# A change to a kernel

A Trainium2 kernel in Tile. Each change is traced through the code before it is run; then its result is given, and at the end why.

## The inputs

From the reference program:

~~~python
D_MODEL = 1024
BATCH = 1
SEQ = 256
DEPTH = 2
N_MIXERS = 2
N_META = 16
D_FF = 2816
CONV_WIDTH = 3
HEAD_DIM = 64
V_DIM = 2 * HEAD_DIM
N_HEADS = D_MODEL // (2 * HEAD_DIM)
ROT_DIM = HEAD_DIM // 4
ROPE_THETA = 500000.0
Q_BLOCK = 128
FRONT_PAD = Q_BLOCK - N_META
N_CONV_LAYERS = (DEPTH + N_MIXERS - 1) // N_MIXERS
N_ATTN_LAYERS = DEPTH // N_MIXERS
NORM_EPS = 1e-6
SUBLN_EPS = 1e-5
NEG_INF = -1e30
HGRN_HEADS = 4
HGRN_KEY = 128
HGRN_VAL = 128
HGRN_KW = HGRN_HEADS * HGRN_KEY
HGRN_VW = HGRN_HEADS * HGRN_VAL
HGRN_CHUNK = 64
POOL_WINDOWS = (2, 4, 8, 16)
POOL_GROUP = 128
POOL_WIDTH = POOL_GROUP * len(POOL_WINDOWS)
FOX_HEADS = 16
FOX_HEAD_DIM = 64
FOX_WIDTH = FOX_HEADS * FOX_HEAD_DIM
FOX_BLOCK = 128
EVEN_IN = 2 * HGRN_KW + 2 * HGRN_VW + 2 * POOL_WIDTH
EVEN_MIX = HGRN_VW + POOL_WIDTH
ODD_IN = 4 * FOX_WIDTH + FOX_HEADS
N_EVEN = (DEPTH + 1) // 2
N_ODD = DEPTH // 2
EPS = 1e-6
_drawn_inputs = setup_inputs
def setup_inputs(seed=0):
    out = dict(first_inputs(seed))
    for name, value in second_inputs(seed + 1).items():
        if name != "x":
            out[name + "_2"] = value
    return out
def setup_inputs(seed=0):
    import zlib
    import numpy as np
    out = dict(_drawn_inputs(seed))
    spreads = {}
    factors = {'attn_subln_g': 4.893,
     'ln_ffn2': 3.231,
     'norm_g_2': 5.641,
     'ada_b_2': 5.787,
     'hgrn_lb_2': 8.0,
     'hgrn_onorm_g_2': 8.0,
     'pool_scale_2': 8.0,
     'fox_b_f_2': 4.202,
     'fox_qnorm_g_2': 8.0,
     'fox_knorm_g_2': 8.0}
    for name, (base, spread) in spreads.items():
        noise = np.random.default_rng([zlib.crc32(name.encode()), seed]).standard_normal(out[name].shape)
        drawn = base * np.exp(spread * noise) if base else spread * noise
        out[name] = __import__('jax').numpy.asarray(drawn.astype(out[name].dtype))
    for name, factor in factors.items():
        out[name] = (out[name] * factor).astype(out[name].dtype)
    return out
~~~

## The kernel

This version passes the check below. Parts that the changes do not touch are left out, as marked.

~~~python
import math
from collections import deque
from contextlib import ExitStack
import numpy as np
import concourse.bass as bass
import concourse.tile as tile
from concourse import mybir
F32 = mybir.dt.float32
F32R = mybir.dt.float32r
BF16 = mybir.dt.bfloat16
U32 = mybir.dt.uint32
AF = mybir.ActivationFunctionType
# ... lines 13 to 15 left out
P = 128
D = 1024
KT = D // P
NMETA = 16
T = 272
TX = 256
DFF = 2816
FT = DFF // P
SUB = 16
UNIT = 8
NCHUNK = 201
NUNIT = 401
# ... lines 28 to 34 stand in the diff
WINDOWS = (2, 4, 8, 16)
class Cols:
    def __init__(self):
        self.at, self.n = {}, 0
    def add(self, name, n):
        self.at[name] = (self.n, self.n + n)
        self.n += n
CV = Cols()
for _i in range(2):
    for _w in ("ffn1", "mix", "ffn2"):
# ... lines 45 to 53 left out
for _l in range(3):
    CV.add(f"lb{_l}", 4)
# ... lines 56 to 100 left out
class Weights:
    def __init__(self, nc, pool, src):
        self.nc, self.pool, self.src = nc, pool, src
# ... lines 104 to 121 left out
    def part(self, u):
        w = UNIT * P
        return self.chunk(u // 2)[:, (u % 2) * w : (u % 2 + 1) * w]
# ... lines 125 to 138 left out
    def half(self, a):
# ... lines 140 to 147 left out
    def take(self, key):
        i = len(self.plan)
        self.plan.append(key)
        u, s = divmod(i, UNIT)
        if s == 0 and u > 0:
            self.split(u + NH - 2, u + NL - 2)
        return self.h[u][:, s * P : (s + 1) * P], self.l[u][:, s * P : (s + 1) * P]
def build(tc, nc, ap, stop=99):
    V, A, G, PE, S = nc.vector, nc.scalar, nc.gpsimd, nc.tensor, nc.sync
    mult, add, sub = ALU.mult, ALU.add, ALU.subtract
    def stt(out, a, s, b, op0, op1, **k):
        V.scalar_tensor_tensor(out=out, in0=a, scalar=s, in1=b, op0=op0, op1=op1, **k)
    def tt(e, out, a, b, op):
        e.tensor_tensor(out=out, in0=a, in1=b, op=op)
    def ts(e, out, a, s1, op0, s2=None, op1=None):
        if op1 is None:
            e.tensor_scalar(out=out, in0=a, scalar1=s1, scalar2=None, op0=op0)
        else:
            e.tensor_scalar(out=out, in0=a, scalar1=s1, scalar2=s2, op0=op0, op1=op1)
    sets = {AF.Silu: "silu_and_others", AF.Sigmoid: "sigmoid_and_others", AF.Exp: "natural_log_exp_and_others", AF.Ln: "natural_log_exp_and_others", ARS: "abs_reciprocal_sqrt_and_small"}
# ... lines 168 to 172 left out
    def act(out, a, f, **k):
        table(f)
        A.activation(out=out, in_=a, func=f, **k)
    glob = tc.tile_pool(name="glob", bufs=1)
    psp = tc.tile_pool(name="psum", bufs=4, space=bass.MemoryType.PSUM)
    with glob as gp, psp as ps, tc.tile_pool(name="tmp", bufs=2) as tp, tc.manual_schedule():
        def acc(tag="acc"):
            return ps.tile([P, 512], F32, tag=tag, name=tag)
        block1 = ExitStack()
        bp = block1.enter_context(tc.tile_pool(name="block1", bufs=1))
        def tmp(tag, n=T, dt=F32, bufs=2, pool=None):
            return (pool or tp).tile([P, n], dt, tag=tag, name=tag, bufs=bufs)
        cv = gp.tile([P, CV.n], F32, name="cv")
# ... lines 186 to 197 stand in the diff
        S.dma_start(out=cv[:, :lam0], in_=ap["cvec"][:, :lam0])
        hk = lambda a, b: S.dma_start(out=H[:, a:b], in_=ap["xT"][:, a:b])
        table(ARS)
        hk(0, 1)
        W.load((4, 4, 8), between=[lambda: hk(1, 2), lambda: hk(2, 4), lambda: hk(4, 6)])
        W.load((8, 8), between=[lambda: hk(6, 8)])
        W.load()
        def cvc(name, j=0, n=1):
            a = CV.at[name][0] + j
            return cv[:, a : a + n]
        def ctc(name, a=0, n=None):
            lo, hi = CT.at[name]
            return ct[:, lo + a : (hi if n is None else lo + a + n)]
        ones, ident = ctc("ones"), ctc("ident")
        V.memset(ones, 1.0)
        sm = gp.tile([P, 16], F32, name="sm")
# ... lines 214 to 220 stand in the diff
        mod = gp.tile([P, 2, 24], F32, name="mod")
        idle = gp.tile([P, 256], BF16, name="idle")
        G.memset(idle, 0.0)
        def warm(n):
            if n:
                p = acc("m")
                for _ in range(n):
                    PE.matmul(p[:, :256], idle[:, :P], idle, start=True, stop=True)
        def mm3(out, w, a, b, start, stop):
            PE.matmul(out, w[0], a, start=start, stop=False)
            PE.matmul(out, w[0], b, start=False, stop=False)
            PE.matmul(out, w[1], a, start=False, stop=stop)
        def ada(dp):
            cond = dp.tile([P, D], F32, name="cond")
# ... lines 235 to 237 left out
            steps = [(l, j) for l in range(2) for j in range(24)]
            raws = {}
            def load(i):
                if i < len(steps):
                    raws[i] = dp.tile([P, D], F32, tag="aw", name="aw", bufs=2)
                    S.dma_start(out=raws[i], in_=ap["ada"][steps[i]])
# ... lines 244 to 260 left out
        lb, oml = lbt[:, 4], lbt[:, 5]
        def mixer_constants():
# ... lines 263 to 269 left out
            rows = [cvc(f"lb{i}", 0, 4) for i in range(3)]
            tt(V, lbt[:, 0], rows[0], rows[1], ALU.max)
            tt(V, lbt[:, 0], lbt[:, 0], rows[2], ALU.max)
            for i in range(3):
                tt(V, lbt[:, 1 + i], rows[i], lbt[:, 0], sub)
            act(lam[:, 0:2], lam[:, 0:2], AF.Exp)
            act(lbt[:, 1:4], lbt[:, 1:4], AF.Exp)
            tt(V, lam[:, 2:3], lam[:, 1:2], lam[:, 0:1], sub)
            ts(V, lam[:, 2:3], lam[:, 2:3], -LAMBDA_INIT, add)
# ... lines 279 to 282 left out
            ts(V, lbt[:, 5], lbt[:, 4], -1.0, mult, 1.0, add)
        def root(out, src, dim, epscol, direct):
            if direct:
                act(out, src, ARS, scale=1.0 / dim, bias=epscol)
            else:
                act(out, src, AF.Ln, scale=1.0 / dim, bias=epscol)
                act(out, out, AF.Exp, scale=-0.5)
        def rstd_stages(src, n, dim, eps, epscol, tag="r", newton=V, pool=None, direct=False):
            w = max(n, T)
            s, r0, v = (tmp(f"rs{i}", w, pool=pool, bufs=1 if pool else 2)[:, :n] for i in range(3))
            r = tmp(tag, w, pool=pool)[:, :n]
            root(r0, src, dim, epscol, direct)
            ts(V, s, src, 1.0 / dim, mult, eps, add)
            yield
            if newton is V:
                tt(V, v, r0, r0, mult)
# ... lines 299 to 305 stand in the diff
            return r
        def rstd(*a, **k):
            g = rstd_stages(*a, **k)
            while True:
# ... lines 310 to 313 left out
        class Stats:
            def __init__(self, n):
                self.n, self.k, self.last = n, 0, None
                self.sacc = tmp("sacc")[:, :n]
            def add(self, src, last=False):
                if self.k == 0:
                    act(self.sacc, src, AF.Square)
                else:
                    sq = tmp("sq", bufs=3)[:, : self.n]
                    act(sq, src, AF.Square)
                    if last:
                        self.last = sq
                    else:
                        tt(G, self.sacc, self.sacc, sq, add)
                self.k += 1
            def sums(self):
                pm = acc("m")[:, : self.n]
                PE.matmul(pm, ones, self.sacc, start=True, stop=self.last is None)
                if self.last is not None:
                    PE.matmul(pm, ones, self.last, start=False, stop=True)
                return pm
# ... lines 335 to 343 stand in the diff
            if first:
                fg, hg, x0 = (tmp(t, pool=bp)[:, :n] for t in ("f1", "f2", "f3"))
                ts(G, fg, fs[:, 0, tok], gpre[:, 0:1], mult, -16.0, mult)
                ts(G, hg, H[:, 0, tok], gpre[:, 0:1], mult)
            if st is not None:
                warm(WARM_SUMS)
                src = st.sums()
                warm(WARM_NORM)
# ... lines 352 to 366 stand in the diff
                if st is not None:
                    t = tmp("bt", bufs=3)[:, :n]
                    stt(t, fs[:, k, tok], -16.0, r, mult, mult)
                    tt(V, h, h, t, add)
                return h
            def low(k):
                if first and k == 0:
# ... lines 374 to 380 stand in the diff
                if not last:
                    act(xh[:, k, dst], h, AF.Copy, scale=gpre[:, k : k + 1])
                if prologue:
                    low(k)
                    if k < 2:
                        W.half(k)
                    elif k % 2 == 0:
                        W.split(k // 2, k // 2)
# ... lines 389 to 398 stand in the diff
        def pre_rstd(pre, n, direct=False):
            return rstd(pre.sums(), n, D, 1e-6, eps6, tag="rpre", direct=direct)
        active = []
        def slot():
# ... lines 403 to 405 left out
        def dense(keys, rhs, n, tag="acc"):
            p = acc(tag)[:, :n]
            for k, key in enumerate(keys):
                a, b = rhs(k)
                mm3(p, W.take(key), a, b, k == 0, k == len(keys) - 1)
# ... lines 411 to 432 stand in the diff
        def xrhs(tok):
            return lambda k: (xh[:, k, tok], xl[:, k, tok])
        def ready_rhs(oh, ol, ready):
            def rhs(k):
                while k not in ready:
# ... lines 438 to 440 left out
        side = deque()
        def side_step():
            if side:
                try:
# ... lines 445 to 457 stand in the diff
                    s = tmp("f2", pool=bp)[:, :n]
                    act(s, t1, AF.Silu)
                    tt(G, s, s, r, mult)
                    state[j] = (s, pu)
                def part2(j):
                    s, pu = state.pop(j)
                    hid = tmp("f3", pool=bp)[:, :n]
# ... lines 465 to 484 stand in the diff
                st = Stats(n)
                for m in range(KT):
                    if m == 1 and between:
                        between()
                        table(ARS)
                    p = dense([(f"{name}_w_down", i, k, m) for k in range(FT)], lambda k: (hh[:, k], hl[:, k]), n)
                    if m == KT - 1:
                        W.ahead()
                    post_tile(st, p, m, tok, gpost)
                    if m < KT - 1:
                        side_step()
                return st
        def out_proj(wname, rhs, n, finish, order=None, mid=None, ahead=True, tags=("acc",) * 4):
            keys = lambda m: [(wname, 0, k, m) for k in range(KT)]
            for m, p in enumerate(dense_group([keys(m) for m in range(4)], rhs, n, order, tags)):
                finish(m, p)
            for m in range(4, KT):
                p = dense(keys(m), rhs, n)
                if m == KT - 2 and mid:
                    table(mid)
                if m == KT - 1 and ahead:
                    W.ahead()
                finish(m, p)
        def conv(pre):
            tok = slice(0, T)
            with tc.tile_pool(name="conv", bufs=1) as cp:
# ... lines 511 to 514 left out
                x = xrhs(tok)
                keys = lambda part, j: [("conv_w_in", 0, k, part * KT + j) for k in range(KT)]
                def evac(j, pb, pc, px):
                    t1 = tmp("f1", pool=bp)
                    tt(V, t1, pc, r, mult)
                    t2 = tmp("f2", pool=bp)
# ... lines 521 to 523 left out
                    br = tmp("f3", pool=bp)
                    tt(V, br, pb, r, mult)
                    yield
                    y = tmp("cy", pool=cp)
                    ts(V, y, u[:, 2:], cvc("convw2", j), mult)
                    stt(y, u[:, 1 : T + 1], cvc("convw1", j), y, mult, add)
                    stt(y, u[:, 0:T], cvc("convw0", j), y, mult, add)
                    m = tmp("cm", pool=cp)
# ... lines 532 to 534 left out
                    act(oh[:, j], m, AF.Copy)
                    yield
                    tt(V, ol[:, j], m, oh[:, j].bitcast(F32), sub)
                def start(*a):
# ... lines 539 to 556 stand in the diff
                return st
        def diff_attention(pre):
            full, tok = slice(0, T), slice(NMETA, T)
            with tc.tile_pool(name="attn", bufs=1) as cp:
# ... lines 561 to 577 left out
                def rope(t, tk, n, tag, e=G, halves=None):
                    sh = tmp("sh", pool=cp)[:, :n]
# ... lines 580 to 591 left out
                def values(h, v):
# ... lines 593 to 596 left out
                    pv = acc("m")
# ... lines 598 to 610 left out
                def head(h, q0):
# ... lines 612 to 624 left out
                    for tl in range(2):
                        for c in range(2):
                            nk = 144 + 128 * tl
# ... lines 628 to 652 left out
                    pa, pb = acc("m"), acc("m")
# ... lines 654 to 657 left out
                    at = cp.tile([P, 3 * P], F32, tag="at", name="at", bufs=3)
# ... lines 659 to 669 left out
                    sq = cp.tile([P, TX], F32, tag="osq", name="osq", bufs=1)
                    act(sq, po, AF.Square)
# ... lines 672 to 674 left out
                    pn = acc("m")[:, :TX]
                    PE.matmul(pn, ones, sq, start=True, stop=True)
                    if fast:
                        rn = rstd(pn, TX, P, 1e-5, eps5)
                    else:
                        rn = rstd(pn, TX, P, 1e-5, eps5, newton=G)
# ... lines 681 to 683 left out
                    stt(o, o, sg, rn, mult, mult)
# ... lines 685 to 687 left out
                    tt(V, ol[:, h], o, oh[:, h].bitcast(F32), sub)
                    ready.add(h)
                ready = set()
                x = xrhs(full)
                xq = xrhs(tok)
                keys = lambda part, j: [("attn_w_qkv", 0, k, part * KT + j) for k in range(KT)]
                def value(h, p):
# ... lines 695 to 706 stand in the diff
                active.append(head(0, q0))
                active.append(key(1, k1))
                value(0, pv)
                slot()
                active.append(head(1, q1))
                for h in range(2, KT):
                    active.append(key(h, raw(dense(keys(1, h), x, T), T, "k")))
                    slot()
                    q1 = raw(dense(keys(0, h), xq, TX), TX, "q")
                    slot()
                    active.append(head(h, q1))
                    if h < KT - 3:
                        pv = dense(keys(2, h - 1), x, T)
                        value(h - 1, pv)
                for h in range(KT - 3 - 1, KT):
                    pv = dense(keys(2, h), x, T)
                    slot()
                    value(h, pv)
                st = Stats(TX)
                out_proj("attn_w_o", ready_rhs(oh, ol, ready), TX, lambda m, p: post_tile(st, p, m, tok, cvc("mix11", 0, KT)), mid=ARS, tags=("acc", "acc", "acc", "m"))
                assert not active
                return st
        tok2, cols2, N2 = slice(NMETA, T), slice(2, 2 + TX), 2 + TX
        x2 = lambda k: (xh[:, k, :N2], xl[:, k, :N2])
# ... lines 731 to 744 left out
        def evac(p, r, use):
# ... lines 746 to 751 left out
            active.append(g)
        def even_mixer(pre):
            with tc.tile_pool(name="even", bufs=1) as cp:
                evp[0] = cp
                inner = ExitStack()
                hp = inner.enter_context(tc.tile_pool(name="hgrn", bufs=1))
                new = lambda name, *shape, dt=F32, **k: cp.tile([P, *shape], dt, name=name, **k)
                newh = lambda name, *shape, dt=F32, **k: hp.tile([P, *shape], dt, name=name, **k)
                lev = newh("lev", len(LEVELS), P)
                cnt = new("cnt", 4, TX)
                pw = new("pw", 4, P)
                a, b = CT2.at["lev"]
                S.dma_start(out=lev, in_=ap["ctab2"][:, a:b])
                a, b = CT2.at["cnt"]
                S.dma_start(out=cnt, in_=ap["ctab2"][:, a:b])
                S.dma_start(out=pw, in_=ap["poolw"])
                both = new("eo", 32 + 2 * KT * TX, dt=F32R)[:, 32:].rearrange("p (s k t) -> p s k t", s=2, t=TX)
# ... lines 769 to 775 stand in the diff
                pads = [new(f"pad{i}", 16 + TX) for i in range(4)]
                for t in pads:
# ... lines 778 to 783 stand in the diff
                flat = lambda t: t.rearrange("p h t -> p (h t)")
                done = {"diagonal": 0, "q": 0, "levels": 0, "v": 0, "norms": 0}
                silu, raw = set(), []
                def split_o(k, o):
                    act(oh[:, k], o, AF.Copy)
                    yield
                    tt(V, ol[:, k], o, oh[:, k].bitcast(F32), sub)
                    ready.add(k)
                def pooled(j, pads, e):
                    yield
                    w, a = 1, 0
                    while w < WINDOWS[j]:
# ... lines 796 to 798 left out
                    t = new("pl", TX, tag="pl", bufs=3)
                    tt(e, t, pads[a][:, 16:], cnt[:, j], mult)
                    tt(e, t, t, pads[0][:, 16:], sub)
                    for _ in range(4):
                        yield
                    while (5, j) not in silu:
                        yield
                    pp = acc("m")[:, :TX]
                    PE.matmul(pp, pw[:, j], t, start=True, stop=True)
                    yield
                    stt(t, pp, cvc("pscale", j), sgb[:, j], mult, mult)
                    yield
                    yield from split_o(4 + j, t)
                cumf = flat(cum)
                todo = (1, 2, 4, 8, 16, 32, 64, 128)
# ... lines 814 to 831 stand in the diff
                            active.append(diagonal())
                        yield
                    while done["levels"] < len(todo) or done["v"] < 4:
                        yield
                    inner.close()
                    hp2 = inner.enter_context(tc.tile_pool(name="hgrn_out", bufs=1))
                    for h in (0, 2):
# ... lines 839 to 879 stand in the diff
                            PE.matmul(p[:, h * P : (h + 1) * P], x[:, h, :P], x[:, h, P:], start=True, stop=True)
                        act(pc.rearrange("p h t -> p (h t)"), p, AF.Copy)
                    else:
                        while not done["diagonal"]:
                            yield
                        mask = lev[:, LEVELS.index(m)].bitcast(U32).unsqueeze(1).to_broadcast([P, 4, P])
                        for hh in range(2):
                            if hh:
                                yield
                            out, pv = scores(hh, x, x)
                            V.copy_predicated(out, mask, pv)
                    done["levels"] += 1
                def scores(hh, a, b):
                    p = acc("m")
                    for i in range(4):
                        h, s = 2 * hh + i // 2, slice(i % 2 * P, (i % 2 + 1) * P)
                        PE.matmul(p[:, i * P : (i + 1) * P], a[:, h, s], b[:, h, s], start=True, stop=True)
                    return pm[:, 2 * hh : 2 * hh + 2].rearrange("p h c t -> p (h c) t"), p.rearrange("p (i t) -> p i t", t=P)
                def diagonal():
                    while done["q"] < 4:
# ... lines 900 to 910 stand in the diff
                        PE.transpose(pt[:, c * P : (c + 1) * P], it[:, c * P : (c + 1) * P], ident)
                    act(vt[:, h].rearrange("p c t -> p (c t)"), pt[:, :TX], AF.Copy)
                    done["v"] += 1
                def gating():
                    while raw:
                        part, h = raw.pop(0)
                        t = (sga if part == 3 else sgb)[:, h]
                        act(t, t, AF.Silu)
                        silu.add((part, h))
                        yield
                def heads(h0, hp2):
                    po = acc("m")
                    for i in range(2):
                        h, c = h0 + i, i * TX
                        PE.matmul(po[:, c : c + P], vt[:, h, 0], pm[:, h, 0], start=True, stop=True)
                        PE.matmul(po[:, c + P : c + TX], vt[:, h, 0], pc[:, h], start=True, stop=False)
                        PE.matmul(po[:, c + P : c + TX], vt[:, h, 1], pm[:, h, 1], start=False, stop=True)
                    sq = hp2.tile([P, 2 * TX], F32, tag="hsq", name="hsq", bufs=2)
                    act(sq, po, AF.Square)
# ... lines 930 to 932 left out
                    pn = acc("m")
                    PE.matmul(pn, ones, sq, start=True, stop=True)
# ... lines 935 to 937 left out
                    done["norms"] += 1
                    if h0:
                        active.append(gating())
# ... lines 941 to 946 left out
                    for i in range(2):
                        h, v = h0 + i, o[:, i * TX : (i + 1) * TX]
                        stt(v, v, cvc("onorm", h), rn[:, i * TX : (i + 1) * TX], mult, mult)
                    while (3, h0 + 1) not in silu:
# ... lines 951 to 958 left out
                    for i in range(2):
                        yield from split_o(h0 + i, o[:, i * TX : (i + 1) * TX])
                def use(part, h, t, cc):
                    if part == 0:
# ... lines 963 to 969 stand in the diff
                        act(pads[h % 2][0][:, 16:], t, AF.Identity, bias=cc)
                        active.append(pooled(h, pads[h % 2], G))
                    else:
# ... lines 973 to 992 stand in the diff
                def finish(m, p):
                    table(AF.Ln)
                    h = H[:, m, tok2]
                    stt(h, p, mod[:, 0, 2 * KT + m : 2 * KT + m + 1], h, mult, add)
                    if stop > 6:
                        g = A2[:, 1, m : m + 1]
                        if m:
                            low(m - 1)
                        act(xh[:, m, cols2], h, AF.Copy, scale=g)
                        pre.add(h)
                        if m == KT - 1:
                            low(m)
                out_proj("even_w_out_2", ready_rhs(oh, ol, ready), TX, finish, ahead=False, tags=("acc", "acc", "acc", "m"))
                assert not active
                inner.close()
                return pre
        def odd_mixer(pre):
            with tc.tile_pool(name="odd", bufs=1) as cp:
# ... lines 1011 to 1066 left out
                done = [0, 0]
# ... lines 1068 to 1078 left out
                def pair(j, qk, sq):
                    last = j == KT - 1
# ... lines 1081 to 1156 left out
                keys = lambda j: [("odd_w_in_2", 0, k, j) for k in range(KT)]
                first = dense_group([keys(32)] + [keys(24 + j) for j in range(3)], x2, N2, tags=("acc", "acc", "acc", "m"))
# ... lines 1159 to 1170 left out
                def value(j):
                    def use(t, cc):
                        v = new("fv", TX, tag="fv", bufs=2)
                        act(v, t, AF.Identity, bias=cc)
                        active.append(values(j, v))
                    evac(dense(keys(2 * KT + j), x2, N2), r, use)
                    slot()
                for j in range(KT):
                    qk = new("qk", 2, TX, tag="qk", bufs=3)
                    sq = new("fsq", 2, TX, tag="fsq", bufs=2)
                    def use(t, cc, part, qk=qk, sq=sq):
                        act(sq[:, part], t, AF.Square, bias=cc)
                        act(qk[:, part], t, AF.Identity, bias=cc)
                    for part in range(2):
                        evac(dense(keys(part * KT + j), x2, N2), r, lambda t, cc, part=part, use=use: use(t, cc, part))
                        slot()
                    active.append(pair(j, qk, sq))
# ... lines 1188 to 1190 left out
                def finish(m, p):
                    h = H[:, m, tok2]
                    stt(h, p, mod[:, 1, 2 * KT + m : 2 * KT + m + 1], h, mult, add)
                    S.dma_start(out=ap["out"][:, m], in_=h)
                out_proj("odd_w_out_2", ready_rhs(oh, ol, ready), TX, finish)
                assert not active
# ... lines 1197 to 1232 stand in the diff
            side_step()
        block1.close()
        if stop > 5:
            pre = even_mixer(pre)
        if stop > 6:
            odd_mixer(pre)
        else:
            S.dma_start(out=ap["out"], in_=H[:, :, NMETA:])
    return W.plan
def pack_inputs(x):
# ... lines 1243 to 1245 left out
    def put(name, v):
        a, b = CV.at[name]
        cvec[: v.shape[0], a:b] = v
    for i in range(2):
        for w in ("ffn1", "mix", "ffn2"):
# ... lines 1251 to 1315 left out
~~~

## The check

Each version is built for the chip and then run in the instruction-level simulator with its race detector on. The run must end, and the outputs must be finite and agree with the reference within bounds. A version can fail by a data race, a semaphore race, a deadlock, NaN or inf, wrong values, a read of memory that it has not written, or a refusal by the build. The simulator fills memory that was never written with NaN and refuses most reads of bytes that still belong to an earlier tile. Tile gives a tile its slot at its first write; tiles of one tag take their slots in the order in which the code first writes them, while other ready work may be reordered; a deadlock over slots is found when the kernel is built.

## Change 1, to the kernel above

~~~diff
--- before.py
+++ after.py
@@ -28,7 +28,7 @@
 NH = 6
 NL = 5
 ROW = 320
-AT = {"x1": 16, "h1": 0, "xc": 16, "x2": 12, "h2": 4, "x3": 20, "h3": 48, "xa": 16, "x4": 0, "h4": 0, "xe": 16, "xo": 16}
+XCOL, HCOL = 16, 0
 WARM_SUMS, WARM_NORM, WARM_START = 4, 14, 24
 LAMBDA_INIT = 0.8 - 0.6 * math.exp(-0.3)
 LEVELS = (1, 2, 4, 8, 16, 32, 64)
@@ -186,12 +186,9 @@
         ct = gp.tile([P, CT.n], F32, name="ct")
         H = gp.tile([P, KT, T], F32, name="H")
         xparts = [gp.tile([P, KT * ROW], F32R, name=n) for n in ("xh", "xl")]
-        xh = xl = None
         def rows(t, a, n):
             return t.rearrange("p (k t) -> p k t", t=ROW)[:, :, a : a + n]
-        def place_x(a):
-            nonlocal xh, xl
-            xh, xl = (rows(t, a, T) for t in xparts)
+        xh, xl = (rows(t, XCOL, T) for t in xparts)
         fs = bp.tile([P, KT, T], F32, name="fs")
         W = Weights(nc, gp, ap["wst"])
         lam0 = CV.at["lam"][0]
@@ -214,7 +211,8 @@
         V.memset(sm[:, 0:1], 1e-6)
         V.memset(sm[:, 1:2], 1e-5)
         V.memset(sm[:, 2:3], D * 1e-6)
-        eps6, eps5, epsD = (sm[:, i : i + 1] for i in range(3))
+        V.memset(sm[:, 3:4], 2.0**-120)
+        eps6, eps5, epsD, least = (sm[:, i : i + 1] for i in range(4)); half_eps = sm[:, 4:5]; V.memset(half_eps, 0.0)
         half = gp.tile([P, 4 * KT], F32, name="half")
         for n, (i, w) in enumerate(((0, "ffn1"), (0, "ffn2"), (1, "ffn1"), (1, "ffn2"))):
             ts(V, half[:, n * KT : (n + 1) * KT], cvc(f"{w}{i}1", 0, KT), 0.5, mult)
@@ -299,7 +297,7 @@
                 stt(v, v, -0.5, s, mult, mult)
                 stt(r, v, 1.5, r0, add, mult)
             else:
-                tt(G, v, r0, r0, mult)
+                act(v, r0, AF.Square)
                 tt(G, v, v, s, mult)
                 ts(G, v, v, -0.5, mult, 1.5, add)
                 tt(G, r, v, r0, mult)
@@ -335,9 +333,8 @@
         def post_tile(st, p, k, tok, gpost):
             st.add(p, k == KT - 1)
             act(fs[:, k, tok], p, AF.Copy, scale=gpost[:, k : k + 1])
-        def boundary(st, tok, gpre, last=False, prologue=False, dst=None, at=None):
-            if at is not None:
-                place_x(at)
+        feed = []
+        def boundary(st, tok, gpre, last=False, prologue=False, dst=None, hold=False):
             n = tok.stop - tok.start
             dst = dst or tok
             first = st is not None and not last
@@ -352,15 +349,16 @@
                 r0, v, r = (tmp(t)[:, :n] for t in ("rs1", "rs2", "r"))
                 act(r0, src, ARS, scale=1.0, bias=epsD)
                 if first:
-                    tt(G, fg, fg, r0, mult)
-                tt(V, v, r0, r0, mult)
-                stt(v, src, D * 1e-6, v, add, mult)
-                if first:
+                    act(v, r0, AF.Square)
+                    tt(V, fg, fg, r0, mult)
+                    stt(v, src, D * 1e-6, v, add, mult)
                     stt(fg, v, 3.0, fg, sub, mult)
-                stt(r, v, 3.0, r0, sub, mult)
-                if first:
                     tt(V, xh[:, 0, dst], fg, hg, add)
                     tt(G, x0, fg, hg, add)
+                else:
+                    tt(V, v, r0, r0, mult)
+                    stt(v, src, D * 1e-6, v, add, mult)
+                stt(r, v, 3.0, r0, sub, mult)
             pre = Stats(n)
             def update(k):
                 h = H[:, k, tok]
@@ -374,7 +372,7 @@
                     tt(G, xl[:, 0, dst], x0, xh[:, 0, dst].bitcast(F32), sub)
                 else:
                     stt(xl[:, k, dst], H[:, k, tok], gpre[:, k : k + 1], xh[:, k, dst].bitcast(F32), mult, sub)
-            for k in range(first, KT):
+            def step(k):
                 h = update(k)
                 if first and k == 1:
                     low(0)
@@ -389,10 +387,16 @@
                 elif not last and k > first:
                     low(k - 1)
                 pre.add(h, last and k == KT - 1)
-            if not last and not prologue:
-                low(KT - 1)
-            if first:
-                pre.add(update(0))
+            def final():
+                if not last and not prologue:
+                    low(KT - 1)
+                if first:
+                    pre.add(update(0))
+            steps = [lambda k=k: step(k) for k in range(first, KT)] + [final]
+            now = 4 if hold else len(steps)
+            for f in steps[:now]:
+                f()
+            feed.extend(steps[now:])
             if prologue:
                 W.split(NH - 2, NL - 2)
             return pre
@@ -411,22 +415,26 @@
                 if k == 3 and active:
                     slot()
             return p
-        def dense_group(keysets, rhs, n, order=None, tags=("acc",) * 4):
+        def dense_group(keysets, rhs, n, order=None, tags=("acc",) * 4, early=1, then=None):
             pl = [acc(tags[i])[:, :n] for i in range(len(keysets))]
             nk = len(keysets[0])
             order = order or list(range(nk))
             for i, k in enumerate(order):
                 a, b = rhs(k)
-                if i:
-                    for p, keys in zip(pl, keysets):
-                        mm3(p, W.take(keys[k]), a, b, False, i == nk - 1)
-                else:
+                if then and i == nk - 1:
+                    then()
+                if i < early:
                     ws = [W.take(keys[k]) for keys in keysets]
                     for part in range(2):
                         for p, w in zip(pl, ws):
-                            PE.matmul(p, w[part], a, start=part == 0, stop=False)
+                            PE.matmul(p, w[part], a, start=part == 0 and i == 0, stop=False)
                     for p, w in zip(pl, ws):
                         PE.matmul(p, w[0], b, start=False, stop=False)
+                else:
+                    for p, keys in zip(pl, keysets):
+                        mm3(p, W.take(keys[k]), a, b, False, i == nk - 1)
+                if feed:
+                    feed.pop(0)()
                 if active:
                     slot()
             return pl
@@ -445,13 +453,14 @@
                     next(side[0])
                 except StopIteration:
                     side.popleft()
-        def ffn(i, name, tok, pre, gpost, between=None, at=0):
+        def ffn(i, name, tok, pre, gpost, between=None):
             n = tok.stop - tok.start
             with tc.tile_pool(name="ffn", bufs=1) as fp:
-                hh, hl = (rows(fp.tile([P, FT * ROW], F32R, name=m), at, n) for m in ("hh", "hl"))
+                hh, hl = (rows(fp.tile([P, FT * ROW], F32R, name=m), HCOL, n) for m in ("hh", "hl"))
                 gu = lambda half, j: [(f"{name}_w_gu", i, k, half * FT + j) for k in range(KT)]
                 x = xrhs(tok)
                 state = {}
+                r = None
                 def part1(j, pg, pu):
                     t1 = tmp("f1", pool=bp)[:, :n]
                     tt(V, t1, pg, r, mult)
@@ -465,20 +474,32 @@
                     tt(V, hid, s, pu, mult)
                     act(hh[:, j], hid, AF.Copy)
                     tt(V, hl[:, j], hid, hh[:, j].bitcast(F32), sub)
-                first = dense_group([gu(0, 0), gu(1, 0), gu(0, 1), gu(1, 1)], x, n, tags=("acc", "m", "acc", "m"))
-                for j in range(2, FT):
+                def norm():
+                    nonlocal r
+                    r = pre_rstd(pre, n, True)
+                steps = lambda j: side_step() if i or name == "ffn2" or j >= 8 else None
+                first = dense_group([gu(h, j) for j in range(3) for h in range(2)], x, n, tags=("acc", "m") * 3, early=3, then=norm)
+                pg3 = dense(gu(0, 3), x, n)
+                part1(0, *first[0:2])
+                pg4 = dense(gu(0, 4), x, n)
+                part1(1, *first[2:4])
+                part2(0)
+                pu = dense(gu(1, 3), x, n, "m")
+                part1(2, *first[4:6])
+                part2(1)
+                part1(3, pg3, pu)
+                part2(2)
+                pu = dense(gu(1, 4), x, n, "m")
+                part1(4, pg4, pu)
+                part2(3)
+                for j in range(5, FT):
                     pg = dense(gu(0, j), x, n)
-                    if i or name == "ffn2" or j >= 8:
-                        side_step()
-                    if j == 2:
-                        r = pre_rstd(pre, n, True)
+                    steps(j)
                     pu = dense(gu(1, j), x, n, "m")
-                    if j == 2:
-                        part1(0, first[0], first[1])
-                        part1(1, first[2], first[3])
-                        part2(0)
                     part1(j, pg, pu)
                     part2(j - 1)
+                    if j < 8:
+                        steps(j)
                 if between is None:
                     table(ARS)
                 part2(FT - 1)
@@ -539,18 +560,23 @@
                     g = evac(*a)
                     next(g)
                     active.append(g)
-                first = dense_group([keys(0, 0), keys(1, 0), keys(2, 0), keys(0, 1)], x, T)
-                for j in range(1, KT):
-                    pb = dense(keys(0, j), x, T) if j > 1 else first.pop()
+                r = None
+                def norm():
+                    nonlocal r
+                    r = pre_rstd(pre, T, True)
+                first = dense_group([keys(part, j) for j in range(2) for part in range(3)], x, T, tags=("acc", "acc", "m", "acc", "m", "m"), early=3, then=norm)
+                for j in range(2, KT):
+                    pb = dense(keys(0, j), x, T)
                     slot()
-                    if j == 1:
-                        r = pre_rstd(pre, T, True)
+                    if j == 2:
+                        start(0, *first[:3])
                     pc = dense(keys(1, j), x, T, "m")
                     slot()
+                    if j == 2:
+                        side_step()
+                        start(1, *first[3:])
                     px = dense(keys(2, j), x, T, "m")
                     side_step()
-                    if j == 1:
-                        start(0, *first)
                     start(j, pb, pc, px)
                 st = Stats(T)
                 out_proj("conv_w_out", lambda k: (oh[:, k], ol[:, k]), T, lambda m, p: post_tile(st, p, m, tok, cvc("mix01", 0, KT)), tags=("acc", "acc", "acc", "m"))
@@ -695,12 +721,14 @@
                     v = cp.tile([P, T], F32, tag="v", name="v", bufs=2)
                     tt(V, v, p, r, mult)
                     active.append(values(h, v))
-                pk, p0, pk1, p1 = dense_group([keys(1, 0), keys(0, 0), keys(1, 1), keys(0, 1)], x, T)
-                r = pre_rstd(pre, T)
+                r = None
+                def norm():
+                    nonlocal r
+                    r = pre_rstd(pre, T)
+                pk, p0, pk1, p1, pv = dense_group([keys(1, 0), keys(0, 0), keys(1, 1), keys(0, 1), keys(2, 0)], x, T, tags=("acc",) * 4 + ("m",), then=norm)
                 q0, k0 = raw(p0[:, NMETA:], TX, "q"), raw(pk, T, "k")
                 k1 = raw(pk1, T, "k")
                 q1 = raw(p1[:, NMETA:], TX, "q")
-                pv = dense(keys(2, 0), x, T, "m")
                 tt(V, C, ctc("ropeC"), r, mult)
                 tt(V, Sn, ctc("ropeS"), r, mult)
                 ks[0] = rope(k0, full, T, "k")
@@ -769,7 +797,8 @@
                 oh, ol = both[:, 0], both[:, 1]
                 ready = set()
                 sga, sgb = new("sga", 4, TX), new("sgb", 4, TX)
-                kk, cum, q = newh("kk", 4, TX), newh("cum", 4, TX), newh("hq", 4, TX)
+                cum, q = newh("cum", 4, TX), newh("hq", 4, TX)
+                ck = newh("ck", 4, TX)
                 vt = new("hvt", 4, 2, P)
                 pm = new("hpm", 4, 2, P)
                 pc = new("hpc", 4, P)
@@ -778,6 +807,7 @@
                     G.memset(t[:, :16], 0.0)
                 pads = [pads[:3], [pads[3]] + pads[1:3]]
                 reset = newh("reset", 4 * TX, tag="hx", bufs=4)
+                kk = newh("kk", 4, TX, tag="hx", bufs=4)
                 G.memset(reset, 1.0)
                 G.memset(reset.rearrange("p (c t) -> p c t", t=64)[:, :, 0:1], 0.0)
                 keys = lambda j: [("even_w_in_2", 0, k, j) for k in range(KT)]
@@ -814,18 +844,18 @@
                 def gates():
                     yield
                     for h in range(4):
-                        ts(V, cum[:, h], cum[:, h], oml[:, h : h + 1], mult, lb[:, h : h + 1], add)
+                        act(cum[:, h], cum[:, h], AF.Identity, scale=oml[:, h : h + 1], bias=lb[:, h : h + 1])
+                    ts(V, cum, cum, 2.0**-63, ALU.max, 1.0, ALU.min)
+                    yield
                     ts(V, kk, cum, -1.0, mult, 1.0, add)
-                    ts(V, cum, cum, 2.0**-63, ALU.max)
-                    yield
                     act(cum, cum, AF.Ln)
-                    yield
-                    lf = newh("lf", 4, TX, tag="hx", bufs=4)
-                    ts(V, lf, cum, 0.0, ALU.min)
-                    V.tensor_tensor_scan(out=cumf, data0=reset, data1=flat(lf), initial=0.0, op0=mult, op1=add)
+                    act(ck, kk, AF.Ln, bias=half_eps)
+                    yield
+                    V.tensor_tensor_scan(out=cumf, data0=reset, data1=cumf, initial=0.0, op0=mult, op1=add)
+                    tt(V, ck, cum, ck, sub)
                     yield
                     for i, m in enumerate(todo):
-                        while i - done["levels"] >= 4:
+                        while i - done["levels"] >= 4 or i == 3 and not done["diagonal"]:
                             yield
                         active.append(level(m))
                         if i == 0:
@@ -839,41 +869,43 @@
                         active.append(heads(h, hp2))
                         yield
                         yield
-                def sides(e, x, m, side, src):
-                    v4 = lambda t: t.rearrange("p h (b two m) -> p (h b) two m", two=2, m=m)
-                    tt(e, v4(x)[:, :, side], v4(x)[:, :, side], v4(src)[:, :, side], mult)
                 def level(m):
                     x = newh("hx", 4, TX, tag="hx", bufs=4)
+                    v4 = lambda t: t.rearrange("p h (b two m) -> p (h b) two m", two=2, m=m)
                     if m <= 32:
-                        v4 = lambda t: t.rearrange("p h (b two m) -> p (h b) two m", two=2, m=m)
-                        c, xv = v4(cum), v4(x)
+                        c, k, xv = v4(cum), v4(ck), v4(x)
                         mid = c[:, :, 0, m - 1 : m].to_broadcast([P, 4 * TX // (2 * m), m])
-                        tt(G, xv[:, :, 0], mid, c[:, :, 0], sub)
+                        tt(G, xv[:, :, 0], mid, k[:, :, 0], sub)
                         tt(V, xv[:, :, 1], c[:, :, 1], mid, sub)
+                        yield
+                        act(x, x, AF.Exp)
                     else:
-                        v4 = lambda t: t.rearrange("p h (c t) -> p h c t", t=64)
-                        c, xv = v4(cum), v4(x)
-                        last = lambda i: c[:, :, i, 63:64]
+                        part = lambda t, i, n=1: t[:, :, 64 * i : 64 * (i + n)]
+                        last = lambda i: cum[:, :, 64 * i + 63 : 64 * i + 64].to_broadcast([P, 4, 64])
                         if m == 64:
                             for i in (0, 2):
-                                tt(G, xv[:, :, i], last(i).to_broadcast([P, 4, 64]), c[:, :, i], sub)
-                                V.tensor_copy(xv[:, :, i + 1], c[:, :, i + 1])
+                                tt(G, part(x, i), last(i), part(ck, i), sub)
+                            yield
+                            for i in range(2):
+                                act(v4(x)[:, :, i], v4(cum)[:, :, 1] if i else v4(x)[:, :, 0], AF.Exp)
                         else:
                             s01 = newh("s01", 4, 1)
-                            tt(G, s01, last(0), last(1), add)
-                            tt(G, xv[:, :, 0], s01.to_broadcast([P, 4, 64]), c[:, :, 0], sub)
-                            tt(G, xv[:, :, 1], last(1).to_broadcast([P, 4, 64]), c[:, :, 1], sub)
-                            V.tensor_copy(xv[:, :, 2], c[:, :, 2])
-                            tt(V, xv[:, :, 3], c[:, :, 3], last(2).to_broadcast([P, 4, 64]), add)
-                    yield
-                    act(x, x, AF.Exp)
-                    yield
-                    sides(G, x, m, 0, kk)
+                            tt(G, s01, last(0)[:, :, 0:1], last(1)[:, :, 0:1], add)
+                            tt(G, part(x, 0), s01.to_broadcast([P, 4, 64]), part(ck, 0), sub)
+                            tt(G, part(x, 1), last(1), part(ck, 1), sub)
+                            tt(V, part(x, 3), part(cum, 3), last(2), add)
+                            yield
+                            act(part(x, 2), part(cum, 2), AF.Exp)
+                            act(part(x, 3), part(x, 3), AF.Exp)
+                            act(part(x, 0, 2), part(x, 0, 2), AF.Exp)
+                    yield
                     while done["q"] < 4:
                         yield
-                    sides(V, x, m, 1, q)
-                    yield
-                    yield
+                    tt(V, v4(x)[:, :, 1], v4(x)[:, :, 1], v4(q)[:, :, 1], mult)
+                    yield
+                    yield
+                    if m == 1:
+                        yield
                     if m == 128:
                         p = acc("m")
                         for h in range(4):
@@ -900,11 +932,13 @@
                         yield
                     yield
                     yield
+                    yield
                     for hh in range(2):
                         out, pv = scores(hh, kk, q)
                         tt(V, out, pv, ident.unsqueeze(1).to_broadcast([P, 4, P]), mult)
                     done["diagonal"] = 1
                 def values(h, it):
+                    yield
                     yield
                     pt = acc("m")
                     for c in range(2):
@@ -963,7 +997,7 @@
                         act(q[:, h], t, AF.Identity, bias=cc)
                         done["q"] += 1
                     elif part == 2:
-                        it = newh("it", TX, tag="it", bufs=2)
+                        it = tmp("sq", bufs=3)[:, :TX]
                         act(it, t, AF.Identity, bias=cc)
                         active.append(values(h, it))
                     elif part == 4:
@@ -973,20 +1007,21 @@
                         late = done["norms"] == 2
                         act((sga if part == 3 else sgb)[:, h], t, AF.Silu if late else AF.Identity, bias=cc)
                         silu.add((part, h)) if late else raw.append((part, h))
-                fs4 = dense_group([keys(4 + h) for h in range(4)], x2, N2)
-                r = pre_rstd(pre, TX, True)
+                r = None
+                def norm():
+                    nonlocal r
+                    r = pre_rstd(pre, TX, True)
+                fs4 = dense_group([keys(j) for j in (4, 5, 6, 7, 0)], x2, N2, tags=("acc",) * 4 + ("m",), then=norm)
                 for h in range(4):
                     t, cc = scaled(fs4[h], r)
                     act(cum[:, h], t, AF.Sigmoid, bias=cc)
-                early = [dense(keys(0), x2, N2, "m")]
-                early.append(dense(keys(1), x2, N2, "m"))
+                early = [fs4[4], dense(keys(1), x2, N2, "m")]
                 active.append(gates())
                 for j in (0, 1, 2, 3, 8, 9, 10, 11, 12, 13, 19, 14, 18, 15, 17, 16, 23, 22, 21, 20):
                     p = early.pop(0) if early else dense(keys(j), x2, N2)
                     evac(p, r, lambda t, cc, j=j: use(*divmod(j, 4), t, cc))
                     slot()
                 pre = Stats(TX)
-                place_x(AT["xo"])
                 modulation(1)
                 def low(m):
                     stt(xl[:, m, cols2], H[:, m, tok2], A2[:, 1, m : m + 1], xh[:, m, cols2].bitcast(F32), mult, sub)
@@ -1197,36 +1232,35 @@
         full, tok = slice(0, T), slice(NMETA, T)
         side.append(ada(bp))
         warm(WARM_START)
-        pre = boundary(None, full, cvc("ffn100", 0, KT), prologue=True, at=AT["x1"])
-        st = ffn(0, "ffn1", full, pre, half[:, 0:KT], at=AT["h1"])
+        pre = boundary(None, full, cvc("ffn100", 0, KT), prologue=True)
+        st = ffn(0, "ffn1", full, pre, half[:, 0:KT])
         if stop <= 1:
             boundary(st, full, None, True)
         else:
-            pre = boundary(st, full, cvc("mix00", 0, KT), at=AT["xc"])
+            pre = boundary(st, full, cvc("mix00", 0, KT), hold=True)
             st = conv(pre)
         if stop == 2:
             boundary(st, full, None, True)
         if stop > 2:
-            pre = boundary(st, full, cvc("ffn200", 0, KT), at=AT["x2"])
-            st = ffn(0, "ffn2", full, pre, half[:, KT : 2 * KT], mixer_constants, at=AT["h2"])
-            pre = boundary(st, full, cvc("ffn110", 0, KT), at=AT["x3"])
-            st = ffn(1, "ffn1", full, pre, half[:, 2 * KT : 3 * KT], at=AT["h3"])
+            pre = boundary(st, full, cvc("ffn200", 0, KT), hold=True)
+            st = ffn(0, "ffn2", full, pre, half[:, KT : 2 * KT], mixer_constants)
+            pre = boundary(st, full, cvc("ffn110", 0, KT), hold=True)
+            st = ffn(1, "ffn1", full, pre, half[:, 2 * KT : 3 * KT])
             if stop == 3:
                 boundary(st, full, None, True)
         if stop > 3:
-            pre = boundary(st, full, cvc("mix10", 0, KT), at=AT["xa"])
+            pre = boundary(st, full, cvc("mix10", 0, KT))
             st = diff_attention(pre)
             if stop == 4:
                 boundary(st, tok, None, True)
         if stop > 4:
-            pre = boundary(st, tok, cvc("ffn210", 0, KT), at=AT["x4"])
-            st = ffn(1, "ffn2", tok, pre, half[:, 3 * KT :], at=AT["h4"])
+            pre = boundary(st, tok, cvc("ffn210", 0, KT), hold=True)
+            st = ffn(1, "ffn2", tok, pre, half[:, 3 * KT :])
             while side:
                 side_step()
             if stop == 5:
                 boundary(st, tok, None, True)
             else:
-                place_x(AT["xe"])
                 modulation(0)
                 pre = boundary(st, tok, A2[:, 0], dst=cols2)
         while side:
~~~

### Trace

1. Hunks in order.
   - `AT` becomes `XCOL, HCOL = 16, 0`. `place_x` goes, and `xh, xl` become fixed views.
   - `sm` gains column 3 (2^-120, `least`) and column 4 (0.0, `half_eps`).
   - The `newton=G` square moves to ScalarE.
   - `boundary` gets `feed`/`hold`, and the Newton step is reordered over `fg`, `v`, `r`.
   - `dense_group` gets `early`, `then`, feed pops and groups of 5 or 6.
   - `ffn` opens with six tiles on `("acc", "m") * 3`.
   - `conv` opens with six tiles, `diff_attention` with five.
   - `even_mixer`: `kk` joins tag `hx`, `ck` is new, `lf` is gone, `it` uses tag `sq`. `gates`, `level`, `diagonal` and `values` are rewritten, and the opening group has five tiles.
   - The call sites drop `at=` and some pass `hold=True`.

2. Views. A row is 320 columns. `xh` covers 16 to 287 and `hh` 0 to 271, both inside the row. `xe` and `xo` were both 16, so the columns 0 and 1 used by `x2` keep the same addresses across the removed `place_x` calls. Closed by `rows(t, XCOL, T)`.

3. Feed. Is a column read before it is written? With `first` true the steps are k=1..7 plus `final`, eight in all; four run at once. These give `xh` 0..4 and `xl` 0..3.
   - Group i=0 reads column 0, then step 5 writes `xh` 5 and `low(4)`.
   - i=1 pops step 6, i=2 pops step 7, and i=3 pops `final`, which does `low(7)` and `pre.add(update(0))`.
   - i=4 reads `xl` 4, already written, and i=7 calls `norm` after all eight adds.
   
   Nothing is left in `feed`.

4. Boundary arithmetic. `v` is r0², then `(src + D*1e-6)*v`. `fg` takes r0 on VectorE, then `(v-3)*fg`. These are the same products as before. `src` is the only PSUM input of its instruction, which is what the Trainium skill's PSUM page asks of VectorE. No GpSimd instruction takes PSUM.

5. Accumulation. `start=part == 0 and i == 0` opens each bank once. i=1 and i=2 add, and the else branch carries the stop at i=7. Each tile has its own bank, and the `norm` matmul writes another bank, so no `first_mm` clears a neighbour.

6. Weights. Up to six takes precede their matmuls. At a crossing into unit u, `W.split(u + 4, u + 3)` runs. With six high and five low units, the evicted one is u-2. Six pending takes reach back only into u-1. Each block issues the same set of keys as before, so the totals hold.

7. PSUM in `ffn`. Three `acc`, three `m`, and `norm` takes the fourth `m`.
   - `pg3` is the fourth `acc`. `part1(0)` reads `first[0]`, then `pg4` takes a freed bank.
   - `part2(0)` reads `first[1]` before `pu` for j=3 needs a fifth `m`.
   - `part2(1)` frees `first[3]` before j=4. From j=5 on at most two are live per tag.
   
   `f2` holds at most two `s` tiles, since `part2(0)` precedes `part1(2)`. Side steps: 17 + 3 = 20, as before, and 14 for the first ffn.

8. `conv`. Three `acc`, three `m`, `norm` the fourth `m`; `pb` for j=2 is the fourth `acc`. `start(0, *first[:3])` comes before the fifth `m` (`pc`) and `start(1, ...)` before `px`. The lines of `evac` that read `px` are left out, but the printed `pb` and `pc` reads are before its yield. `side_step` count: 2 + 5 = 7, as before.

9. Attention and even groups. Four `acc` plus one `m` and one for `norm`. In even, `dense(keys(1), ..., "m")` makes three. All fit in four.

10. Tag `hx`, four slots. `reset`, `kk`, x(1) and x(2) fill it. x(4) follows the scan, the last reader of `reset`. x(8) is i=3, which waits for `done["diagonal"]`, set after both `scores(hh, kk, q)`. `diagonal` needs only the four `q` tiles, so no cycle forms. Later appends require `i - done["levels"] < 4`. The `it` tiles take `sq` (bufs=3) and are read a few slots later by the transposes. This closes for slots, provided the left-out body of `slot` advances every generator.

11. Level algebra. `ck = cum - ln(kk)`, so `exp(mid - ck)` is `kk*exp(mid - cum)`.
    - m=64: blocks 0 and 2 are written by GpSimd and exponentiated; blocks 1 and 3 come from `exp(cum)`.
    - m=128: parts 0, 1 and 3 are written, then part 2 directly from `cum`.
    
    Every quarter of `x` is written before the scores. The scan now has `data1` equal to `out` element for element, one pass, with `lf` not needed since `min 1` precedes the log.

12. The logarithm's domain. `ts(V, cum, cum, 2.0**-63, ALU.max, 1.0, ALU.min)` bounds the gate to [2^-63, 1], with 1 included. Then `ts(V, kk, cum, -1.0, mult, 1.0, add)` gives exactly 0 when the gate is 1. `act(ck, kk, AF.Ln, bias=half_eps)` adds column 4, and the printed line is `V.memset(half_eps, 0.0)`. Despite its name the bias is zero. `least`, 2^-120, is set beside it, and no printed line reads it. So Ln is asked for 0 wherever the gate is 1.

13. Does the gate reach 1? The gate is `lb + oml*sigmoid`. In fp32 it rounds to 1 when `oml*(1 - sigmoid)` is under about 3e-8, that is a preactivation above roughly 17, or less with a high `lb`. The inputs multiply `norm_g_2` by 5.641, `ada_b_2` by 5.787 and `hgrn_lb_2` by 8. With 4·128·256 gates, saturation of at least one is likely, though the base draws are not printed.

14. What follows from ln 0. `ck` is -inf, `tt(V, ck, cum, ck, sub)` makes +inf, and `mid - inf` is -inf. Exp gives 0, the true product for `kk` = 0. No inf meets another of opposite sign in the printed lines, so the final output may stay finite. The infinity still stands in `ck` and `x` on the way. The old code multiplied by `kk` directly and took the log only of values at least 2^-63, so it never formed it.

15. Weighing. Slots, banks, feed order and weights close. The one open fault is the unguarded Ln of `kk`, certain for any gate at exactly 1 and likely with these scaled inputs. The forecast is a non-finite value inside the even mixer. If no gate saturates, or only the outputs are tested for finiteness, the version passes.

Verdict before the run: it produces NaN or inf (chance of passing: 30 in 100).

### Result

The version produced NaN or inf.

~~~text
NonfiniteError: dt.float32@kk_12788_set:[[1024, 128], [1, 1024]]_acted has 259 nonfinite elements, 0.197601318359375%
~~~

## Trying a fix

Steps 12 to 14 found it. The message's `kk_12788`, `_acted`, is the input of `act(ck, kk, AF.Ln, bias=half_eps)`: 259 of 128 × 1024 elements, 0.1976 percent, are ln 0. The bias must be positive yet vanish beside 2^-24, the least nonzero `kk`.

~~~diff
--- before.py
+++ after.py
@@ -213,5 +213,5 @@
         V.memset(sm[:, 2:3], D * 1e-6)
         V.memset(sm[:, 3:4], 2.0**-120)
-        eps6, eps5, epsD, least = (sm[:, i : i + 1] for i in range(4)); half_eps = sm[:, 4:5]; V.memset(half_eps, 0.0)
+        eps6, eps5, epsD, least = (sm[:, i : i + 1] for i in range(4)); half_eps = sm[:, 4:5]; V.memset(half_eps, 2.0**-63)
         half = gp.tile([P, 4 * KT], F32, name="half")
         for n, (i, w) in enumerate(((0, "ffn1"), (0, "ffn2"), (1, "ffn1"), (1, "ffn2"))):
~~~

Ln now gets at least 2^-63, the floor already used for `cum`, so `ck` stays finite. A nonzero `kk` is at least 2^-24, and adding 2^-63 rounds away. A saturated gate contributes a factor of 2^-63 times an exponential of at most about 1, far below the bounds, and `diagonal` still reads the exact `kk`. No tile, slot or instruction is added. The remaining risk is a second fault that the early stop hid, such as a race or a slot in left-out lines. Chance of passing: 90 in 100.

The patched version passed the check.

The run confirms that a positive bias in column 4 closes the fault and that no second fault stood behind it in the check; the patched version was not run on a chip. The patch cures it: Ln never gets 0. It gives up an exact zero factor in the levels for a saturated gate, while `diagonal` keeps the exact `kk`. `half_eps` now holds no half epsilon, and no printed line reads `least`; both could be tidied.

## Why change 1 failed

The deciding rule, that a nonfinite activation result fails even where the outputs might stay finite, comes from the message.

In `gates`, the kernel before change 1 took Ln only of `cum`, after `ALU.max` with `2.0**-63`; `level` used `kk` as a factor, where 0 does no harm.

For a chip the matter is open. If Ln(0) gives minus infinity, `ck` becomes plus infinity and the later Exp gets minus infinity, which the Trainium skill ("ScalarE: Activation LUTs") gives as measured to be 0, the right factor.

The trace in hindsight. Step 12 decided it, by reading the value that `half_eps` holds. Step 14 rightly followed the infinity to an Exp of minus infinity and expected possibly finite outputs; the result settles that the check objects on the way. Step 13's saturation was a guess from the scale factors, since the base draws are not printed; the result bears it out. Step 10 rested on the left-out body of `slot`, and step 8 on left-out lines of `evac`; the patched version keeps both parts unchanged and passes.

To carry over. When a product with a factor is moved into an exponent as that factor's logarithm, check whether the factor can be exactly 0 and read the value of the bias meant to guard it, not its name.
